# A change to a kernel

A Trainium2 kernel in raw Bass. Each change is traced through the code before it is run; then its result is given, and at the end why.

## The inputs

From the reference program:

~~~python
D_MODEL = 1024
BATCH = 1
SEQ = 512
DEPTH = 2
HEAD_DIM = 64
BLOCK = 128
A_Q_HEADS = 8
A_KV_HEADS = 2
A_WINDOW = 128
B_Q_HEADS = 8
B_KV_HEADS = 2
CMP_LEN = 32
CMP_STRIDE = 16
CMP_HIDDEN = 128
SLC_LEN = 64
N_SLC = 16
N_LOCAL_SLC = 2
B_WINDOW = 512
D_FF = 2816
CONV_WIDTH = 3
ROPE_THETA = 10000.0
EPS = 1e-6
TINY = 1e-30
A_WIDTH = A_Q_HEADS * HEAD_DIM
A_KV_WIDTH = A_KV_HEADS * HEAD_DIM
B_WIDTH = B_Q_HEADS * HEAD_DIM
B_KV_WIDTH = B_KV_HEADS * HEAD_DIM
N_NSA_GATES = 3 * B_Q_HEADS
IN_SIZES = (A_WIDTH, A_KV_WIDTH, A_KV_WIDTH,
            B_WIDTH, B_KV_WIDTH, B_KV_WIDTH, B_KV_WIDTH, B_KV_WIDTH, B_KV_WIDTH, B_KV_WIDTH,
            N_NSA_GATES, D_MODEL, D_MODEL)
IN_COLS = sum(IN_SIZES)
N_A_LAYERS = DEPTH // 2
N_B_LAYERS = DEPTH - N_A_LAYERS
DN_HEADS = 8
DN_HEAD_DIM = D_MODEL // DN_HEADS
DN_WIDTH = DN_HEADS * DN_HEAD_DIM
CONV_K = 4
DN_CHUNK = 64
DA_HEADS = 8
DA_HEAD_DIM = D_MODEL // (2 * DA_HEADS)
DA_V_DIM = 2 * DA_HEAD_DIM
Q_BLOCK = 128
def setup_inputs(seed=0):
    out = dict(first_inputs(seed))
    for name, value in second_inputs(seed + 1).items():
        if name != "x":
            out[name + "_2"] = value
    return out
def setup_inputs(seed=0):
    import zlib
    import numpy as np
    out = dict(_drawn_inputs(seed))
    spreads = {}
    factors = {'cmp_b1': 3.075,
     'ffn_conv_b': 3.242,
     'a_norm_w_2': 6.255,
     'b_lambda_2': 7.12,
     'b_subln_w_2': 6.424}
    for name, (base, spread) in spreads.items():
        noise = np.random.default_rng([zlib.crc32(name.encode()), seed]).standard_normal(out[name].shape)
        drawn = base * np.exp(spread * noise) if base else spread * noise
        out[name] = __import__('jax').numpy.asarray(drawn.astype(out[name].dtype))
    for name, factor in factors.items():
        out[name] = (out[name] * factor).astype(out[name].dtype)
    return out
~~~

## The kernel

This version passes the check below. Parts that the changes do not touch are left out, as marked.

~~~python
from contextlib import ExitStack, contextmanager
import math
import numpy as np
import concourse.bass as bass
from concourse import mybir
F32 = mybir.dt.float32
I32 = mybir.dt.int32
U32 = mybir.dt.uint32
F32R = mybir.dt.float32r
ALU = mybir.AluOpType
ACT = mybir.ActivationFunctionType
AX = mybir.AxisListType.X
P = 128
T = 512
NT = T // P
D = 1024
KD = D // P
LAYERS = 2
HD = 64
# ... lines 20 to 29 left out
SCALE = HD ** -0.5
# ... lines 31 to 36 left out
NG, EPG, NE = 4, 8, 32
JOBS = 48
# ... lines 39 to 59 left out
for _n, _w in (("ident", 128), ("ones", 128), ("perm", 128), ("tri", 128), ("causal", 128),
               ("band", 128), ("later", 128), ("cmp", 4 * NC), ("strictT", 128), ("levels", 7 * 128),
               ("invf", 1), ("eps", 1), ("lneps", 1), ("one", 1), ("iota8", 8), ("iota32", 32),
               ("places", 128), ("job", 1), ("rowid", 8)):
# ... lines 64 to 69 left out
class Sequence:
    def __init__(self, eng, settled, old, new, *channels):
        self.eng, self.settled, self.old, self.new = eng, settled, old, new
# ... lines 73 to 79 left out
    def step(self, mark=None, ch=None, inc=1):
        ch = ch or self.chief
        self.n[ch] = self.n.get(ch, 0) + inc
        if mark:
            self.new.marks[self.tag + mark] = {ch: (self.n[ch], [name for name, _ in self.loops])}
        return inc
    def note(self, mark):
        self.new.marks[self.tag + mark] = {ch: (n, [name for name, _ in self.loops])
# ... lines 88 to 105 left out
    def at(self, mark, of=None, back=None, first=False):
        counts = self.old.marks.get(self.tag + mark) or self.old.marks.get(mark)
        if counts is None:
            return 1
        ch = of or next(iter(counts))
        n, loops = counts[ch]
        return self.value(ch, n, [] if first else loops, back)
# ... lines 113 to 127 left out
    def loop(self, name, count):
        start = dict(self.n)
        self.eng.sem_inc(self.settled, 1)
# ... lines 131 to 139 left out
    def count_of(self, tile, low, high):
        self.eng.sem_inc(self.settled, 1)
        return self.eng.value_load(tile, min_val=low, max_val=high)
def build(nc, ins, out, old, new):
    ctx = ExitStack()
    with ctx:
        def sb(name, shape, dt=F32):
            return ctx.enter_context(nc.sbuf_tensor(name, shape, dt))
        def semaphore(name):
            return ctx.enter_context(nc.semaphore(name))
        pe_done, act_done, dve_done, pool_done = (semaphore(n) for n in ("pe_done", "act_done", "dve_done", "pool_done"))
        slot_used = semaphore("slot_used")
        weights_cast, weights_split = semaphore("weights_cast"), semaphore("weights_split")
        settled = semaphore("settled")
        const_in, positions_in, gains_in, small_in, result_out = (
            semaphore(n) for n in ("const_in", "positions_in", "gains_in", "small_in", "result_out"))
        x_in = [semaphore(f"x_in{k}") for k in range(KD)]
        rows_gathered, rows_scattered, rows_written = (
            [semaphore(f"{n}{i}") for i in range(2)] for n in ("rows_gathered", "rows_scattered", "rows_written"))
        rows_back = [semaphore(f"rows_back{t}") for t in range(NT)]
# ... lines 160 to 170 stand in the diff
            return const[:, CC[name][0]:CC[name][1]]
        ident, ones, perm = cc("ident"), cc("ones"), cc("perm")
        small = sb("small", [P, max(SM_COLS, S2_COLS)])
        scratch = sb("scratch", [P, 4, 8], I32)
        def s2(name):
            return small[:, S2[name][0]:S2[name][1]]
# ... lines 177 to 199 left out
        def take(*dims):
            n = int(np.prod(dims))
            start = used[0]
            used[0] += -(-n // 8) * 8
            assert used[0] <= ARENA, used[0]
            part = arena[:, start:start + n]
            if len(dims) > 1:
                letters = "abcd"[:len(dims)]
                part = part.rearrange(f"p ({' '.join(letters)}) -> p {' '.join(letters)}",
                                      **dict(zip(letters, dims)))
            return part
# ... lines 211 to 224 left out
        gate = take(NT, 24)
# ... lines 226 to 331 left out
        yt = ehigh[:, 8:12]
        y2 = ew[:, 0:8].rearrange("p (a b) c -> p a b c", b=2)
# ... lines 334 to 337 left out
        rc = take(24, NT)
        idx = take(JOBS)
        jobs = take(JOBS)
        jwork = take(1, NE + 8)
        place_hot, job_hot, chosen_of = take(2 * NT, P), take(2 * NT, JOBS), take(2 * NT, NE)
        spot = take(4, 2 * NT)
        sums_diag = place_hot[:, 0:NT]
# ... lines 345 to 350 stand in the diff
        sg = take(EFF)
        hs = take(EFF)
        hT_high, hT_low = take(4, P), take(4, P)
        ym = take(D)
        ew_r, ehigh_r = ([rounded(f"{name}_r{p}", part[:, p:p + 1])[:, 0] for p in range(SLOTS_JOB)]
# ... lines 356 to 360 left out
        hd = {m: nc.dram_tensor(f"rows_in_{m}", (T, D), F32, kind="Internal").ap() for m in ("m0", "m1")}
        yd = {m: nc.dram_tensor(f"rows_out_{m}", (2 * T, D), F32, kind="Internal").ap() for m in ("m0", "m1")}
# ... lines 363 to 390 left out
        def _(sp):
            seq = Sequence(sp, settled, old, new, "dma_const", "dma_pos", "dma_gains", "dma_x", "dma_out", "dma_small")
# ... lines 393 to 410 left out
            def fill(i0, i1):
                with sp.Fori(i0, i1) as i:
                    for r in range(R):
                        used(i, r)
                        sp.dma_start(ring[:, r, :], wstream[bass.ds(i * R + r, 1)]
                                     .rearrange("o p n -> (o p) n")).then_inc(slot_in[r], 16)
            def fill_experts(m):
# ... lines 418 to 420 left out
                def expert(job):
                    return sp.value_load(jobs[0:1, bass.ds(job, 1)].bitcast(I32), min_val=0, max_val=NE - 1)
                def load(p, src):
                    sp.dma_start(ew[:, p, :], src.rearrange("o p n -> (o p) n")).then_inc(expert_in[m][p], 16)
                def up_rows(e, k):
                    return w13[bass.ds(e * 8 + (m * NE * 8 + k), 1)]
                def down_rows(e, f):
                    return w2[bass.ds(e * 4 + (m * NE * 4 + f), 1)]
# ... lines 429 to 461 left out
        def _(pool):
            seq = Sequence(pool, settled, old, new, "pool", "dma_g0", "dma_g1", "dma_y0", "dma_y1")
            pool.sem_inc(pool_done, seq.step(inc=16))
# ... lines 465 to 470 left out
            for l in range(LAYERS):
                with seq.layer(l):
                    for n in range(16):
                        pool.wait_ge(act_done, seq.at(f"gates.d{n}"))
                        pool.tensor_tensor(big[:, n * T:(n + 1) * T], big[:, n * T:(n + 1) * T], rs, ALU.mult) \
                            .then_inc(pool_done, seq.step(f"gates.s{n}"))
            levels = cc("levels").rearrange("p (s c) -> p s c", s=7)
# ... lines 478 to 483 left out
            def broadcast_terms(g):
                if g:
                    pool.wait_ge(pe_done, seq.at(f"d{g - 1}.rows"))
                    pool.wait_ge(dve_done, seq.at(f"d{g - 1}.qd"))
                pool.tensor_tensor(chunks(tg_b[0]), four_times(cc("tri")), per_token(G, g), ALU.mult) \
# ... lines 489 to 517 left out
            def at(table):
                return bass.IndirectOffsetOnAxis(ap=table, axis=0)
            for m in ("m0", "m1"):
                pool.wait_ge(dve_done, seq.at(f"{m}.start"))
                pool.sem_inc(settled, 1)
# ... lines 523 to 535 left out
                def number(dst, table, job, numbered):
                    pool.sem_inc(settled, 1)
                    pool.tensor_copy(dst.bitcast(I32), table[:, bass.ds(job, 1)].bitcast(I32)).then_inc(numbered, 1)
                    pool.wait_ge(numbered, job + 1)
                    pool.sem_inc(settled, 1)
                def gather(job):
                    number(gidx, token_of, job, gather_number[mi])
                    pool.indirect_dma_start(out=xg, out_offset=None, in_=hd[m],
                                            in_offset=at(gidx.bitcast(U32)),
# ... lines 545 to 550 stand in the diff
                    pool.indirect_dma_start(out=yd[m], out_offset=at(sidx.bitcast(U32)),
                                            in_=ym, in_offset=None,
                                            bounds_check=2 * T - 1, oob_is_err=False) \
                        .then_inc(rows_scattered[mi], 16)
                gather(0)
                for job in range(2):
# ... lines 557 to 562 stand in the diff
                    gather(i + 3)
                    pool.wait_ge(rows_scattered[mi], i * 16 + 16)
                    scatter(i)
                pool.wait_ge(rows_scattered[mi], n * 16)
                scatter(last)
                pool.wait_ge(rows_gathered[mi], n * 16 + 48)
                pool.wait_ge(rows_scattered[mi], n * 16 + 16)
        @blk.tensor
        def _(pe):
            seq = Sequence(pe, settled, old, new, "pe", "slot", "split_pe")
            pe.sem_inc(pe_done, seq.step(inc=64))
            pe.sem_inc(slot_used, seq.step(ch="slot", inc=R))
            for mi in range(2):
                pe.sem_inc(expert_used[mi], SLOTS_JOB)
# ... lines 577 to 643 left out
            def idle_products(n, bank):
                for _ in range(n):
                    pe.matmul(psum[:, bank, :], ones, const[:, 0:512], start=True, stop=True)
# ... lines 647 to 681 left out
            for l in range(LAYERS):
              with seq.layer(l):
# ... lines 684 to 726 left out
                def gate_step(i):
                    n, k = i // KD, i % KD
                    if k == 0:
                        pe.wait_ge(act_done, seq.at(f"gates.d{n - 1}" if n else "tm.e3"))
# ... lines 731 to 733 left out
                    if k == KD - 1:
                        mm.then_inc(slot_used, seq.step(f"gates.t{n}", ch="slot"))
                def scores(p):
# ... lines 737 to 742 left out
                    for g in range(2):
                        rows = slice(HD * g, HD * g + HD)
                        q = {"A": fm[rows, QA + j], "cmp": fm[rows, QB + j]}.get(kind, turned_q[rows, j])
                        keys = kcp[rows, g, :] if kind == "cmp" else \
                            keys_r[rows, KEYS[kind], kts[0] * P:(kts[-1] + 1) * P]
# ... lines 748 to 781 left out
                pe.wait_ge(act_done, seq.at("n1.col"))
# ... lines 783 to 879 left out
            for n in range(4, 24):
                for k in range(KD):
                    dn_step(n, k)
                if n == 4:
                    pe.wait_ge(dve_done, seq.at("ab.g"))
                    pe.matmul(psum[:, 5, 0:32], cc("tri"), bg[:, G, :], start=True, stop=True)
# ... lines 886 to 889 left out
            def four(bank, lhsT, rhs, mark):
# ... lines 891 to 893 left out
                mm.then_inc(pe_done, seq.step(mark))
            def turn4(bank, src, mark):
# ... lines 896 to 898 left out
                mm.then_inc(pe_done, seq.step(mark))
            def prepare(g, i):
# ... lines 901 to 910 left out
                elif i == 2:
# ... lines 912 to 914 left out
                    pe.matmul(psum[:, 7, :], ones, tg_b[1], start=True, stop=True).then_inc(pe_done, seq.step(f"d{g}.rows"))
# ... lines 916 to 1017 left out
            def experts(m, xsrc):
# ... lines 1019 to 1021 left out
                for k in range(KD):
# ... lines 1023 to 1027 left out
                    if k == 3:
# ... lines 1029 to 1033 left out
                        mm.then_inc(pe_done, seq.step(f"{m}.rc"))
# ... lines 1035 to 1050 left out
                pe.matmul(psum[:, 1, 0:NT * NE], cc("strictT"), flat(rt[2]), start=True, stop=False)
# ... lines 1052 to 1057 left out
                pe.matmul(psum[0:1, 3, 0:JOBS], jwork[0:JOBS, 0, NE:NE + 1], ident[0:JOBS, 0:JOBS], start=True, stop=True) \
                    .then_inc(pe_done, seq.step(f"{m}.jrow"))
                idle_products(5, 2)
                for n in range(2 * NT):
                    if n % NT == 0:
                        pe.wait_ge(dve_done, seq.at(f"{m}.hot{n // NT}"))
                    mm = pe.matmul(psum[:, 0, 0:JOBS], place_hot[:, n, :], job_hot[:, n, :],
# ... lines 1065 to 1077 left out
                def turn_h():
                    for f in range(4):
                        mm = pe.transpose(psum[:, hidden_b, f * P:(f + 1) * P], hs[:, f * P:(f + 1) * P], ident)
                    mm.then_inc(hidden_turned[mi], 1)
# ... lines 1082 to 1086 left out
                                     [ehigh_r[p][:, c], ew_r[p][:, c]], k == 0, k == KD - 1)
                    mm.then_inc(expert_used[mi], 1)
                def down(p, f, value):
                    pe.wait_ge(expert_split[mi], value)
                    for half in range(2):
                        c = slice(half * 512, (half + 1) * 512)
# ... lines 1093 to 1099 stand in the diff
                pe.wait_ge(rows_high[mi], 1)
                pe.wait_ge(rows_low[mi], 1)
                for k in range(KD):
                    if k == 6:
                        pe.wait_ge(rows_gathered[mi], 48)
                        turn_x()
                    up(k, k, k + 1)
                with pe.Fori(0, last) as i:
# ... lines 1108 to 1117 left out
                    pe.wait_ge(hidden_high[mi], i + 1)
                    pe.wait_ge(hidden_low[mi], i + 1)
                    pe.wait_ge(output_out[mi], i + 1)
# ... lines 1121 to 1124 left out
                pe.wait_ge(hidden_high[mi], n)
                pe.wait_ge(hidden_low[mi], n)
                pe.wait_ge(output_out[mi], n)
# ... lines 1128 to 1132 left out
                idle_products(5, 6)
# ... lines 1134 to 1136 left out
                for t in range(NT):
                    pe.wait_ge(dve_done, seq.at(f"{m}.yt{t}"))
                    for k in range(KD - 1):
                        mm = pe.transpose(psum[:, k, t * P:(t + 1) * P], yt[:, t, k * P:(k + 1) * P], ident)
# ... lines 1141 to 1146 left out
                for t in range(NT):
                    mm = pe.transpose(psum[:, 0, t * P:(t + 1) * P], yt[:, t, (KD - 1) * P:KD * P], ident)
# ... lines 1149 to 1152 left out
            pe.sem_inc(settled, 1)
# ... lines 1154 to 1221 left out
            def wo2_step(r, k):
                pe.wait_ge(dve_done, seq.at(f"oo.lo{k}"))
                pe.sem_inc(settled, 1)
# ... lines 1225 to 1271 left out
            pe.sem_inc(settled, 1)
# ... lines 1273 to 1285 left out
        def _(act):
            seq = Sequence(act, settled, old, new, "act", "dma_h0", "dma_h1", "dma_b0", "dma_b1", "dma_b2", "dma_b3", "cast", "stream_act")
            seq.step(ch="stream_act", inc=R)
            act.sem_inc(act_done, seq.step(inc=64))
            for mi in range(2):
                act.sem_inc(output_out[mi], 1)
# ... lines 1292 to 1297 left out
            def cast_weights(passed_over=0):
# ... lines 1299 to 1301 left out
                act.activation(highs[:, r % HIGHS, :], ring[:, r, :], ACT.Copy) \
                    .then_inc(weights_cast, seq.step(ch="cast"))
                seq.step(ch="stream_act")
            def high(stage, k, dst, src):
                act.wait_ge(dve_done, seq.at(f"{stage}.h{k}"))
                act.activation(dst[:, k, :], src[:, k, :], ACT.Copy) \
                    .then_inc(act_done, seq.step(f"{stage}.hi{k}"))
            def highs_of(stage, dst, src):
                for k in range(KD):
                    act.activation(dst[:, k, :], src[:, k, :], ACT.Copy) \
# ... lines 1312 to 1314 left out
            def first_weights(high):
                for dst in high:
                    r, value = seq.arrival("stream_act")
                    act.wait_ge(slot_in[r], value)
                    act.activation(dst, ring[:, r, :], ACT.Copy) \
                        .then_inc(weights_cast, seq.step(ch="cast"))
                    seq.step(ch="stream_act")
            def highs_and_squares(stage, arrived, gain):
                for k in range(KD):
                    arrived(k)
                    act.activation(oab8_r[:, k, :], x[:, k, :], ACT.Copy, scale=gain[:, k:k + 1]) \
                        .then_inc(act_done, seq.step(f"{stage}.hi{k}"))
                    act.activation(sq[:, k, :], x[:, k, :], ACT.Square).then_inc(act_done, seq.step(f"{stage}.sq{k}"))
            def rstd(stage, div=D, eps="eps", bank=7):
# ... lines 1329 to 1332 left out
                act.activation(rs, rs, ACT.Exp, scale=-0.5).then_inc(act_done, seq.step(f"{stage}.rs"))
# ... lines 1334 to 1336 left out
            for l in range(LAYERS):
              with seq.layer(l):
# ... lines 1339 to 1354 left out
                for r in range(2, NFM):
# ... lines 1356 to 1361 left out
                    if r == 3:
                        act.wait_ge(pe_done, seq.at("n1.cols"))
                        act.activation(token_rs, psum[:, 7, 0:NT], ACT.Copy).then_inc(act_done, seq.step())
                        act.activation(minus_token_rs, psum[:, 7, 0:NT], ACT.Copy, scale=-1.0) \
                            .then_inc(act_done, seq.step("n1.col"))
# ... lines 1367 to 1385 left out
                def exps(p):
# ... lines 1387 to 1390 left out
                    for g in range(2):
# ... lines 1392 to 1395 left out
                        act.activation(pbuf[:, u, 0:width(p)], psum[:, u, 0:width(p)], ACT.Exp, bias=c[:, 1, :],
                                       scale=SCALE, accum_out=c[:, 2, :]).then_inc(act_done, seq.step(f"h{p}.e"))
                def evict(p):
# ... lines 1399 to 1406 left out
                    act.activation(dst, src, ACT.Copy).then_inc(act_done, seq.step(f"h{p}.t"))
# ... lines 1408 to 1416 left out
                for t in (3, 0, 1, 2):
                    act.activation(values[:, :, t, :], psum[:, 4 + t, 0:3 * P].rearrange("p (b c) -> p b c", b=3), ACT.Copy,
                                   scale=token_rs[:, t:t + 1]).then_inc(act_done, seq.step())
                    act.activation(gate[:, t, :], psum[:, 4 + t, GATE_C:TM_COLS], ACT.Exp, scale=minus_token_rs[:, t:t + 1]) \
                        .then_inc(act_done, seq.step(f"tm.e{t}"))
                for p in range(0, NP, 2):
# ... lines 1423 to 1430 left out
                    if p % 4 == 2:
                        n = p // 4
                        act.wait_ge(slot_used, seq.at(f"gates.t{n}"))
                        act.activation(big[:, n * T:(n + 1) * T], psum[:, 7, :], ACT.Copy) \
                            .then_inc(act_done, seq.step(f"gates.d{n}"))
# ... lines 1436 to 1446 left out
                def gates_on(r):
                    act.wait_ge(pool_done, seq.at(f"gates.s{r}"))
                    act.wait_ge(pool_done, seq.at(f"gates.s{8 + r}"))
# ... lines 1450 to 1458 left out
                for r in range(8):
# ... lines 1460 to 1464 left out
                    act.activation(y[:, r, :], psum[:, r % 4, :], ACT.Copy).then_inc(act_done, seq.step(f"out.d{r}"))
# ... lines 1466 to 1518 left out
            def da_high(k):
                act.wait_ge(act_done, seq.at(f"m0.x{k}"))
                act.activation(sq3_r[:, k, :], x[:, k, :], ACT.Copy).then_inc(act_done, seq.step(f"xda.hi{k}"))
            def layer_norm(stage, which, sq_, rs_, banks=(7, 6)):
# ... lines 1523 to 1527 left out
                act.activation(rs_, psum[:, banks[1], :], ACT.Ln, bias=cc("lneps"), scale=1.0 / D) \
                    .then_inc(act_done, seq.step())
                act.wait_ge(act_done, seq.so_far())
                act.activation(rs_, rs_, ACT.Exp, scale=-0.5).then_inc(act_done, seq.step(f"{stage}.rs"))
                for k in range(KD):
                    if k == 4 and stage in ROUTED:
                        act.wait_ge(pe_done, seq.at(f"{ROUTED[stage]}.rc"))
                        act.activation(s2("ab")[:, 0:NT + 36], psum[:, 5, 0:NT + 36], ACT.Copy)                             .then_inc(act_done, seq.step(f"{stage}.rc"))
                    act.wait_ge(dve_done, seq.at(f"{stage}.n{k}"))
                    act.activation(x[:, k, :], x[:, k, :], ACT.Identity, bias=norm_rows[:, 2 * which + 1, k:k + 1],
                                   scale=norm_rows[:, 2 * which, k:k + 1]).then_inc(act_done, seq.step(f"{stage}.x{k}"))
# ... lines 1539 to 1542 left out
            for k in range(KD):
                act.wait_ge(dve_done, seq.at(f"L{LAYERS - 1}.n4.x{k}"))
                act.activation(xh[:, k, :], x[:, k, :], ACT.Copy).then_inc(act_done, seq.step(f"xdn.hi{k}"))
            def decay_terms():
# ... lines 1547 to 1554 left out
                act.activation(sc[:, 2, :], sc[:, 1, :], ACT.Exp, scale=-1.0).then_inc(act_done, seq.step())
                act.wait_ge(act_done, seq.so_far())
                act.activation(sc[:, 2, :], sc[:, 2, :], ACT.Ln, bias=cc("one")).then_inc(act_done, seq.step("ab.sp"))
            act.wait_ge(dve_done, seq.at("dn.zeros"))
            def dn_out(n):
                act.wait_ge(slot_used, seq.at(f"dn.t{n}"))
                if n >= 24:
                    act.activation(z_of(n - 24), psum[:, DN_BANK[n], :], ACT.Copy).then_inc(act_done, seq.step(f"dn.d{n}"))
                else:
                    if n >= 4:
                        act.wait_ge(dve_done, seq.at(f"dn.v{n - 4}"))
                    act.activation(U3[:, n % 4, 3:T + 3], psum[:, DN_BANK[n], :], ACT.Copy) \
# ... lines 1567 to 1583 left out
            def norm_scale(which):
                logs_and_exponentials()
                for m in which:
                    act.wait_ge(pe_done, seq.at(f"nq{m}.ss"))
                    act.activation(norm_sq[m % 4], psum[:, norm_bank(m), :], ACT.Ln, bias=cc("eps")) \
                        .then_inc(act_done, seq.step(f"nq{m}.ln"))
                act.wait_ge(act_done, seq.so_far())
                for m in which:
                    act.activation(norm_sq[m % 4], norm_sq[m % 4], ACT.Exp, scale=-0.5) \
                        .then_inc(act_done, seq.step(f"nq{m}.rs"))
            for n in range(24):
# ... lines 1595 to 1605 left out
                if n == 6:
                    act.wait_ge(pe_done, seq.at("ab.gc"))
                    act.activation(bg[:, GC, :], psum[:, 5, 0:32], ACT.Copy).then_inc(act_done, seq.step("ab.gcc"))
# ... lines 1609 to 1620 left out
            def level_out(g, lev):
# ... lines 1622 to 1624 left out
                act.activation(T1_b[lev % 2], psum[:, 0, :], ACT.Copy).then_inc(act_done, seq.step(f"d{g}.Ts{lev}"))
            def new_values(g, t):
# ... lines 1627 to 1629 left out
                act.activation(vn_b, psum[:, 3, 0:P], ACT.Copy).then_inc(act_done, seq.step(f"d{g}.vn{t}"))
# ... lines 1631 to 1633 left out
            def out_log(g):
# ... lines 1635 to 1637 left out
                act.activation(osq_b, psum[:, 1, :], ACT.Ln, bias=cc("eps"), scale=1.0 / P) \
                    .then_inc(act_done, seq.step(f"d{g}.ln"))
            def out_scale(g):
                act.wait_ge(act_done, seq.at(f"d{g}.ln"))
                act.activation(osq_b, osq_b, ACT.Exp, scale=-0.5).then_inc(act_done, seq.step(f"d{g}.ors"))
            def zo_hi(g):
                act.wait_ge(dve_done, seq.at(f"d{g}.z"))
                act.activation(zo_high[g], z_of(g), ACT.Copy).then_inc(act_done, seq.step(f"zo.hi{g}"))
# ... lines 1646 to 1698 left out
            def experts(m, which):
# ... lines 1700 to 1703 left out
                rows = hd[m].rearrange("(t p) d -> p t d", p=P)
                for i in range(8):
                    t, half, c = i // 2, i % 2, i // 4
                    act.wait_ge(pe_done, seq.at(f"{m}.tm{i}"))
                    act.activation(htm[:, t, 512 * half:512 * half + 512], psum[:, 4 + i % 4, :], ACT.Copy) \
                        .then_inc(act_done, seq.step(f"{m}.h{i}"))
                    if i % 4 == 3:
                        act.wait_ge(act_done, seq.at(f"{m}.h{i}"))
                        act.dma_start(rows[:, 2 * c:2 * c + 2], htm[:, 2 * c:2 * c + 2]) \
                            .then_inc(rows_written[c], seq.step(f"{m}.hd{c}", ch=f"dma_h{c}", inc=16))
                act.wait_ge(dve_done, seq.at(f"{m}.d"))
                act.activation(rc[:, 9, :], rc[:, 8, :], ACT.Exp).then_inc(act_done, seq.step(f"{m}.e2"))
# ... lines 1716 to 1720 left out
                def cast(p, landed):
                    act.wait_ge(expert_in[mi][p], landed)
                    act.activation(ehigh_r[p], ew[:, p, :], ACT.Copy).then_inc(expert_cast[mi], 1)
                def rows_out(job):
                    act.wait_ge(rows_turned[mi], job + 1)
                    act.activation(xT_high_r.rearrange("p k c -> p (k c)"), psum[:, 0:2, :].rearrange("p b c -> p (b c)"),
                                   ACT.Copy).then_inc(rows_high[mi], 1)
                def silu(used):
                    act.wait_ge(expert_used[mi], used)
                    act.activation(sg, psum[:, 2, :], ACT.Silu).then_inc(gate_silu[mi], 1)
                def hidden_out(job):
                    act.wait_ge(hidden_turned[mi], job + 1)
                    act.activation(hT_high_r.rearrange("p f c -> p (f c)"), psum[:, 6, :], ACT.Copy) \
                        .then_inc(hidden_high[mi], 1)
# ... lines 1735 to 1741 stand in the diff
                for c in range(KD + AHEAD):
                    if c == 6:
                        rows_out(0)
                    cast(c, 16)
                silu(SLOTS_JOB + KD)
# ... lines 1747 to 1760 left out
                rows = yd[m].rearrange("(c t p) d -> t p c d", p=P, c=2)
                for t in range(NT):
                    act.dma_start(y2[:, t], rows[t]).then_inc(rows_back[t], seq.step(f"{m}.y2{t}", ch=f"dma_b{t}", inc=16))
# ... lines 1764 to 1766 left out
                for t in range(NT):
                    act.wait_ge(dve_done, seq.at(f"{m}.yt{t}"))
                    act.activation(sq4[:, 0:2, :].rearrange("p a t -> p (a t)"), yt[:, t, :], ACT.Copy,
                                   accum_out=rc[:, 0, t:t + 1]).then_inc(act_done, seq.step(f"{m}.sy{t}"))
# ... lines 1771 to 1775 left out
            act.sem_inc(settled, 1)
            for half in range(2):
# ... lines 1778 to 1780 left out
                for t in range(NT):
                    act.activation(vda[:, t, 512 * half:512 * half + 512], psum[:, 4 * half + t, :], ACT.Copy) \
# ... lines 1783 to 1785 left out
            def qk_out(r):
# ... lines 1787 to 1789 left out
                act.activation(dst[:, hd_, :], psum[:, bank, :], ACT.Copy).then_inc(act_done, seq.step(f"qk.d{r}"))
# ... lines 1791 to 1796 left out
            def exps2(u):
# ... lines 1798 to 1802 left out
                for s_ in range(2):
                    act.activation(pda[:, 2 * (u % 3) + s_, 0:w], psum[:, 2 * (u % 2) + s_, 0:w], ACT.Exp,
                                   bias=c[:, 2 + s_:3 + s_], scale=SCALE, accum_out=c[:, 4 + s_:5 + s_]) \
                        .then_inc(act_done, seq.step(f"a{u}.e"))
            def head_out(hd_):
                act.wait_ge(pe_done, seq.at(f"a{4 * hd_ + 3}.o"))
                act.activation(oda[:, hd_, :], psum[:, 6, :], ACT.Copy).then_inc(act_done, seq.step())
                act.activation(osq[:, hd_, :], psum[:, 6, :], ACT.Square).then_inc(act_done, seq.step(f"dan.sq{hd_}"))
                seq.note(f"dan.in{hd_}")
            def head_log(hd_):
                act.wait_ge(pe_done, seq.at(f"dan.ss{hd_}"))
                act.activation(osq[:, hd_, :], psum[:, 6, :], ACT.Ln, bias=cc("eps"), scale=1.0 / P) \
                    .then_inc(act_done, seq.step(f"dan.ln{hd_}"))
            def head_exp(hd_):
                act.wait_ge(act_done, seq.at(f"dan.ln{hd_}"))
                act.activation(osq[:, hd_, :], osq[:, hd_, :], ACT.Exp, scale=-0.5) \
                    .then_inc(act_done, seq.step(f"dan.rs{hd_}"))
            def head_high(hd_):
                act.wait_ge(dve_done, seq.at(f"dan.o{hd_}"))
                act.activation(kda_r[hd_], oda[:, hd_, :], ACT.Copy).then_inc(act_done, seq.step(f"oo.hi{hd_}"))
# ... lines 1823 to 1825 left out
            for u in range(NU):
# ... lines 1827 to 1832 left out
                act.activation(ptd[:, u % 2, 0:w], psum[:, 4, 0:w], ACT.Copy).then_inc(act_done, seq.step(f"a{u}.t"))
# ... lines 1834 to 1857 left out
        def _(dve):
            seq = Sequence(dve, settled, old, new, "dve", "split", "stream_dve")
            seq.step(ch="stream_dve", inc=R)
            dve.sem_inc(dve_done, seq.step(inc=64))
# ... lines 1862 to 1911 left out
            def make_angles():
# ... lines 1913 to 1917 left out
                dve.tensor_scalar(ang, pf, cc("invf"), None, ALU.mult).then_inc(dve_done, seq.step())
# ... lines 1919 to 2187 left out
            def rows(v, n=NT):
                return v.unsqueeze(1).to_broadcast([P, n, v.shape[1]])
            def across(v, w):
                return v.unsqueeze(2).to_broadcast([P, v.shape[1], w])
            def chunks(v):
                return v.rearrange("p (t c) -> p t c", c=P)
            def step(*args, mark=None, op=None):
                op(*args).then_inc(dve_done, seq.step(mark))
                dve.wait_ge(dve_done, seq.so_far())
# ... lines 2197 to 2270 left out
            def beta_rows(g):
                dve.wait_ge(act_done, seq.at(f"d{g}.dec"))
                dve.wait_ge(pe_done, seq.at(f"d{g}.rows"))
# ... lines 2274 to 2284 left out
            def first_level(g):
# ... lines 2286 to 2288 left out
                dve.tensor_tensor(chunks(X_b[g % 3]), rows(ident), chunks(K0_b), ALU.subtract) \
                    .then_inc(dve_done, seq.step())
                dve.wait_ge(pe_done, seq.at(f"d{g}.K0T"))
                dve.tensor_tensor(chunks(M_b[g % 2]), rows(ident), chunks(psum[:, 6, :]), ALU.subtract) \
# ... lines 2293 to 2383 left out
            def fold_router(m, which):
                w, weighed = router[:, int(m[1])], rs2[:, 0:KD * 36].rearrange("p (k c) -> p k c", c=36)
                step(weighed, w, across(norm_rows[:, 2 * which + 1, :], 36), ALU.mult, op=dve.tensor_tensor)
# ... lines 2387 to 2389 left out
                step(w, w, across(norm_rows[:, 2 * which, :], 36), ALU.mult, op=dve.tensor_tensor, mark=f"fold{m}")
# ... lines 2391 to 2404 left out
            def experts(m):
                dve.wait_ge(pe_done, seq.at(f"{m}.lk{KD - 1}"))
                dve.wait_ge(act_done, seq.at({"m0": "l0.rc", "m1": "l1.rc"}[m]))
# ... lines 2408 to 2412 left out
                TT, TS, STT = dve.tensor_tensor, dve.tensor_scalar, dve.scalar_tensor_tensor
                gl, el = lg[:, :, 0:NG], lg[:, :, NG:NG + NE]
                def col(i):
                    return rc[:, i, :]
# ... lines 2417 to 2420 left out
                reduce(col(0), gl, ALU.max)
                step(g0, gl, across(col(0), NG), ALU.subtract, op=TT, mark=f"{m}.ge")
                step(g2, gl, across(col(0), NG), ALU.is_equal, op=TT)
                step(g2, g2, rows(cc("iota8")[:, 0:NG]), ALU.mult, op=TT)
                reduce(col(3), g2, ALU.max)
                step(g2, g2, across(col(3), NG), ALU.is_equal, op=TT)
                step(g3, g2, 1.0, BIG, ALU.subtract, ALU.mult, op=TS)
                dve.wait_ge(act_done, seq.at(f"{m}.gx"))
                reduce(col(1), g1, ALU.add)
                dve.reciprocal(col(2), col(1)).then_inc(dve_done, seq.step())
# ... lines 2431 to 2433 left out
                for v, op in ((g2, ALU.mult), (g3, ALU.add)):
                    step(groups(rt[4]), groups(el if op == ALU.mult else rt[4]),
                         v.unsqueeze(3).to_broadcast([P, NT, NG, EPG]), op, op=TT)
                for c in range(2):
                    oh = rt[c]
                    reduce(col(4 + c), rt[4], ALU.max)
                    step(oh, rt[4], across(col(4 + c), NE), ALU.is_equal, op=TT)
                    step(oh, oh, rows(cc("iota32")), ALU.mult, op=TT)
                    reduce(col(6 + c), oh, ALU.max)
                    step(oh, oh, across(col(6 + c), NE), ALU.is_equal, op=TT)
# ... lines 2444 to 2447 left out
                step(rt[2], rt[0], rt[1], ALU.add, op=TT, mark=f"{m}.chosen")
                so_far = rt[4]
                dve.tensor_copy(so_far[:, 0, :], rt[2][:, 0, :]).then_inc(dve_done, seq.step())
                step(so_far[:, 1, :], rt[2][:, 0, :], rt[2][:, 1, :], ALU.add, op=TT)
                step(so_far[:, 2, :], so_far[:, 1, :], rt[2][:, 2, :], ALU.add, op=TT)
                step(so_far[:, 3, :], so_far[:, 2, :], rt[2][:, 3, :], ALU.add, op=TT, mark=f"{m}.sums")
                step(col(8), col(5), col(4), ALU.subtract, op=TT, mark=f"{m}.d")
                dve.wait_ge(pe_done, seq.at(f"{m}.count"))
                count, n_jobs, ends, starts = (psum[:, 2, 0:NE], *(rt[5][:, q, :] for q in range(3)))
                step(n_jobs, count, 1.0, None, ALU.is_ge, op=TS)
# ... lines 2458 to 2460 left out
                before, of_job = jwork[0:JOBS, 0, 0:NE], jwork[0:JOBS, 0, NE:NE + 1]
                step(before, ends[0:JOBS, :], cc("job")[0:JOBS], None, ALU.is_le, op=TS)
                reduce(of_job, before, ALU.add)
                step(of_job, of_job, float(NE - 1), None, ALU.min, op=TS, mark=f"{m}.jcol")
                step(rnd[:, 1:2], ends[:, NE - 1:NE], -1.0, None, ALU.add, op=TS)
                step(rnd[:, 0:1].bitcast(I32), rnd[:, 1:2], op=dve.tensor_copy)
                dve.wait_ge(pe_done, seq.at(f"{m}.jrow"))
                step(jobs[0:1].bitcast(I32), psum[0:1, 3, 0:JOBS], op=dve.tensor_copy, mark=f"{m}.rnd")
                dve.wait_ge(pe_done, seq.at(f"{m}.rank"))
                step(starts, ends, n_jobs, ALU.subtract, op=TT)
                rank = psum[:, 1, 0:NT * NE].rearrange("p (t c) -> p t c", c=NE)
                rk, job, whole, pos = (spot[:, q, :] for q in range(4))
# ... lines 2473 to 2477 left out
                step(chosen_of, rows(starts, 2 * NT), rt_all[:, 0:2 * NT], ALU.mult, op=TT)
                reduce(job, chosen_of, ALU.add)
                step(whole, rk, float(P), None, ALU.is_ge, op=TS)
                for n in (2, 3):
                    step(whole, rk, float(n * P), whole, ALU.is_ge, ALU.add, op=STT)
                dve.tensor_tensor(job, job, whole, ALU.add).then_inc(dve_done, seq.step())
                dve.scalar_tensor_tensor(pos, whole, -float(P), rk, ALU.mult, ALU.add).then_inc(dve_done, seq.step())
                dve.wait_ge(dve_done, seq.so_far())
                step(job_hot, rows(cc("places")[:, 0:JOBS], 2 * NT), across(job, JOBS), ALU.is_equal, op=TT)
                step(job_hot, job_hot, across(cc("rowid"), JOBS), ALU.mult, op=TT)
                for c in range(2):
                    half = slice(NT * c, NT * c + NT)
                    step(place_hot[:, half], rows(cc("places")), across(pos[:, half], P), ALU.is_equal, op=TT,
                         mark=f"{m}.hot{c}")
                dve.wait_ge(act_done, seq.at(f"{m}.e2"))
                step(col(10), col(9), 1.0, None, ALU.add, op=TS)
                dve.reciprocal(col(11), col(10)).then_inc(dve_done, seq.step())
                dve.wait_ge(dve_done, seq.so_far())
                step(col(12), col(2), col(11), ALU.mult, op=TT)
                step(col(13), col(12), col(9), ALU.mult, op=TT)
                dve.wait_ge(pe_done, seq.at(f"{m}.numbers"))
                step(idx, psum[:, 0, 0:JOBS], 0.0, float(1 << 20), ALU.is_equal, ALU.mult, op=TS)
                step(idx, psum[:, 0, 0:JOBS], -1.0, idx, ALU.add, ALU.add, op=STT)
                step(token_of, idx, float(T), -float(T), ALU.is_ge, ALU.mult, op=TS)
                step(token_of, token_of, idx, ALU.add, op=TT)
                dve.tensor_copy(token_of.bitcast(I32), token_of).then_inc(dve_done, seq.step())
                dve.tensor_copy(idx.bitcast(I32), idx).then_inc(dve_done, seq.step(f"{m}.idx"))
                dve.wait_ge(dve_done, seq.so_far())
                last = seq.count_of(rnd[0:1, 0:1].bitcast(I32), LAST_MIN, LAST_MAX)
# ... lines 2507 to 2512 stand in the diff
                def rows_rest(job):
                    dve.wait_ge(rows_high[mi], job + 1)
                    TT(xT_low_r.rearrange("p k c -> p (k c)"), psum[:, 0:2, :].rearrange("p b c -> p (b c)"),
                       xT_high_r.rearrange("p k c -> p (k c)").bitcast(F32), ALU.subtract).then_inc(rows_low[mi], 1)
                def gated(job):
                    dve.wait_ge(gate_silu[mi], job + 1)
                    TT(hs, sg, psum[:, 3, :], ALU.mult).then_inc(hidden_made[mi], 1)
                def hidden_rest(job):
                    dve.wait_ge(hidden_high[mi], job + 1)
                    TT(hT_low_r.rearrange("p f c -> p (f c)"), psum[:, 6, :],
                       hT_high_r.rearrange("p f c -> p (f c)").bitcast(F32), ALU.subtract).then_inc(hidden_low[mi], 1)
# ... lines 2524 to 2529 stand in the diff
                with dve.Fori(0, last) as i:
                    for t in range(SLOTS_JOB):
                        if t == 3:
                            hidden_rest(i)
                        if t == 8:
# ... lines 2535 to 2537 left out
                hidden_rest(last)
                meet(f"{m}.back")
                def row_sums(t):
                    dve.wait_ge(act_done, seq.at(f"{m}.sy{t}"))
                    dve.tensor_scalar(sums_diag[:, t, :], ident, rc[:, 0, t:t + 1], 1.0 / ALPHA, ALU.mult, ALU.mult) \
# ... lines 2543 to 2551 stand in the diff
                    if k < KD:
                        dve.wait_ge(pe_done, seq.at(f"{m}.f{k}"))
                        add_mix(m, k, psum[:, k % (KD - 1), :])
                    if k == 0:
                        row_sums(NT - 1)
# ... lines 2557 to 2573 left out
            def maxima2(u):
# ... lines 2575 to 2578 left out
                dve.tensor_tensor(banks[:, :, w - P:w], banks[:, :, w - P:w], rows(cc("causal"), 2), ALU.add) \
# ... lines 2580 to 2636 left out
def constants():
# ... lines 2638 to 2671 left out
    put("places", i[None, :])
    put("job", i[:, None])
# ... lines 2674 to 2777 left out
~~~

## The check

Each version is built for the chip and then run in the instruction-level simulator with its race detector on. The run must end, and the outputs must be finite and agree with the reference within bounds. A version can fail by a data race, a semaphore race, a deadlock, NaN or inf, wrong values, a read of memory that it has not written, or a refusal by the build. The simulator fills memory that was never written with NaN and refuses most reads of bytes that still belong to an earlier tile.

## Change 1, to the kernel above

~~~diff
--- before.py
+++ after.py
@@ -160,11 +160,11 @@
         slot_in = [semaphore(f"slot_in{r}") for r in range(R)]
         expert_in = [[semaphore(f"expert_in{m}_{p}") for p in range(SLOTS_JOB)] for m in range(2)]
         (expert_used, expert_cast, expert_split, rows_turned, rows_high, rows_low, gate_silu, hidden_made,
-         hidden_turned, hidden_high, hidden_low, output_out, gather_number, scatter_number) = (
+         hidden_turned, hidden_high, hidden_low, output_out, gather_number, scatter_number, gate_number) = (
             [semaphore(f"{n}{m}") for m in range(2)]
             for n in ("expert_used", "expert_cast", "expert_split", "rows_turned", "rows_high", "rows_low",
                       "gate_silu", "hidden_made", "hidden_turned", "hidden_high", "hidden_low", "output_out",
-                      "gather_number", "scatter_number"))
+                      "gather_number", "scatter_number", "gate_number"))
         psum = ctx.enter_context(nc.psum_tensor("psum", [P, 8, 512], F32))
         const = sb("const", [P, CC_COLS])
         def cc(name):
@@ -345,6 +345,8 @@
         token_of = chosen_of.rearrange("p n e -> p (n e)")[:, 0:JOBS]
         gidx = take(1)
         sidx = take(1)
+        gate_col = take(1)
+        gate_of = take(JOBS)
         rnd = take(4)
         xg = take(D)
         xT_high, xT_low = take(KD, P), take(KD, P)
@@ -545,6 +547,7 @@
                                             bounds_check=T - 1, oob_is_err=False) \
                         .then_inc(rows_gathered[mi], 16)
                 def scatter(job):
+                    pool.tensor_copy(gate_col, gate_of[:, bass.ds(job, 1)]).then_inc(gate_number[mi], 1)
                     number(sidx, idx, job, scatter_number[mi])
                     pool.wait_ge(output_out[mi], job + 2)
                     pool.sem_inc(settled, 1)
@@ -557,6 +560,7 @@
                     pool.wait_ge(rows_turned[mi], job + 1)
                     pool.wait_ge(rows_gathered[mi], job * 16 + 32)
                     gather(job + 1)
+                pool.wait_ge(dve_done, seq.at(f"{m}.gate"))
                 with pool.Fori(0, last) as i:
                     pool.wait_ge(rows_turned[mi], i + 3)
                     pool.wait_ge(rows_gathered[mi], i * 16 + 64)
@@ -1093,7 +1097,12 @@
                         mm = product(psum[:, down_b[half], :], [hT_high_r[:, f, :], hT_low_r[:, f, :]],
                                      [ehigh_r[p][:, c], ew_r[p][:, c]], f == 0, f == 3)
                     mm.then_inc(expert_used[mi], 1)
-                idle_products(8, 7)
+                pe.wait_ge(dve_done, seq.at(f"{m}.ghot"))
+                for c in range(2 * NT):
+                    mm = pe.matmul(psum[:, 6, 0:JOBS], place_hot[:, c, :], job_hot[:, c, :],
+                                   start=(c == 0), stop=(c == 2 * NT - 1))
+                mm.then_inc(pe_done, seq.step(f"{m}.gates"))
+                idle_products(4, 7)
                 pe.wait_ge(rows_gathered[mi], 32)
                 turn_x()
                 idle_products(2, 7)
@@ -1735,7 +1744,8 @@
                 def result_out(job, used):
                     act.wait_ge(expert_used[mi], used)
                     act.wait_ge(rows_scattered[mi], job * 16 + 16)
-                    act.activation(ym, psum[:, 4:6, :].rearrange("p b c -> p (b c)"), ACT.Copy) \
+                    act.wait_ge(gate_number[mi], job + 1)
+                    act.activation(ym, psum[:, 4:6, :].rearrange("p b c -> p (b c)"), ACT.Copy, scale=gate_col) \
                         .then_inc(output_out[mi], 1)
                 act.wait_ge(rows_written[0], seq.at(f"{m}.hd0"))
                 act.wait_ge(rows_written[1], seq.at(f"{m}.hd1"))
@@ -2507,6 +2517,10 @@
                 n = last + 1
                 meet(f"{m}.ex")
                 mi = int(m[1])
+                dve.sem_inc(settled, 1)
+                step(job_hot, rows(cc("places")[:, 0:JOBS], 2 * NT), across(job, JOBS), ALU.is_equal, op=TT)
+                step(job_hot, job_hot, across(rc[:, 12:14, :].rearrange("p c t -> p (c t)"), JOBS), ALU.mult, op=TT,
+                     mark=f"{m}.ghot")
                 def split(p, value):
                     dve.wait_ge(expert_cast[mi], value)
                     TT(ew_r[p], ew[:, p, :], ehigh_r[p].bitcast(F32), ALU.subtract).then_inc(expert_split[mi], 1)
@@ -2524,6 +2538,9 @@
                 for c in range(KD + AHEAD):
                     if c == 6:
                         rows_rest(0)
+                    if c == 2:
+                        dve.wait_ge(pe_done, seq.at(f"{m}.gates"))
+                        dve.tensor_copy(gate_of, psum[:, 6, 0:JOBS]).then_inc(dve_done, seq.step(f"{m}.gate"))
                     split(c, c + 1)
                 gated(0)
                 rows_rest(1)
@@ -2543,9 +2560,7 @@
                         .then_inc(dve_done, seq.step(f"{m}.dg{t}"))
                 for t in range(NT):
                     dve.wait_ge(rows_back[t], seq.at(f"{m}.y2{t}"))
-                    step(yt[:, t, :], y2[:, t, 0, :], col(12)[:, t:t + 1], None, ALU.mult, op=TS)
-                    dve.scalar_tensor_tensor(yt[:, t, :], y2[:, t, 1, :], col(13)[:, t:t + 1], yt[:, t, :],
-                                                  ALU.mult, ALU.add).then_inc(dve_done, seq.step(f"{m}.yt{t}"))
+                    TT(yt[:, t, :], y2[:, t, 0, :], y2[:, t, 1, :], ALU.add).then_inc(dve_done, seq.step(f"{m}.yt{t}"))
                     if t:
                         row_sums(t - 1)
                 for k in range(KD + 2):
~~~

### Trace

1. Hunks in order.
 - Semaphores: adds the pair `gate_number`, one per router `mi`.
 - Arena: adds `gate_col = take(1)` and `gate_of = take(JOBS)`.
 - Pool `scatter`: adds a copy `gate_of[:, job]` to `gate_col`, incrementing `gate_number[mi]`.
 - Pool: adds a wait on `{m}.gate` before the `Fori`.
 - PE: replaces 8 idle products by a wait on `{m}.ghot`, 8 matmuls into `psum[:, 6, 0:48]`, mark `{m}.gates`, and 4 idle products.
 - ACT `result_out`: adds a wait `gate_number >= job + 1` and `scale=gate_col`.
 - DVE after `meet(f"{m}.ex")`: rebuilds `job_hot`, multiplied by rc rows 12 and 13.
 - DVE prologue at c == 2: copies bank 6 to `gate_of`, mark `{m}.gate`.
 - DVE tail: two gated operations become one sum of the two `y2` halves.

2. Space. `take` rounds to 8 words, so `take(1)` costs 8 and `take(48)` costs 48: 56 words, 224 bytes per partition. ARENA and the running total are left out, so the sum cannot be formed. The printed semaphore lists are below the 256 on the core, of which some are reserved, even with two more, for any plausible R.

3. DVE rebuild. Is `job` still the job index per token? It is `spot[:, 1, :]`, finished by `dve.tensor_tensor(job, job, whole, ALU.add)` with a wait, and no printed line writes it again. Old readers of `job_hot` are the PE numbering matmuls; DVE passed `dve.wait_ge(pe_done, seq.at(f"{m}.numbers"))` before this overwrite. The rc slice `rc[:, 12:14, :]` flattens as (c t), 8 values. Index n of `place_hot`, `job_hot` and `rt_all[:, 0:2 * NT]` is also c*NT + t. Row 12 comes from `col(2)*col(11)` and row 13 from `col(12)*col(9)`, both through `step`, which waits. Each [P, 8] becomes [P, 8, 48] by `across`. Order and shapes agree.

4. PE matmuls. `lhsT = place_hot[:, c, :]` is [128 tokens, 128 places] and `rhs = job_hot[:, c, :]` is [128, 48]. The sum over 8 terms gives, for place p and job j, the gate of the one token-choice there, and 0 where no token sits. Is `place_hot` intact? Its alias `sums_diag` is written only by `row_sums`, in the tail after `meet(f"{m}.back")`. `token_of` aliases `chosen_of`, not this. Output is 192 bytes in one bank; `start` is on c == 0 only, so the bits of bank 6 are cleared once.

5. Bank 6 neighbours. Earlier, ACT reads `psum[:, 4 + i % 4, :]` into `htm`, so i = 2 and 6 use bank 6. The replaced idle products wrote bank 7, used by i = 3 and 7, at this place. The new group also waits for `ghot`, issued after DVE's `meet(f"{m}.ex")`. The body of `meet` is left out. Separately, ACT waits on `rows_written` before its casts, and the DMAs behind those follow its own wait on `{m}.h{i}`. Pool gathers from those rows too. Nothing printed leaves the bank open.
 Afterwards `turn_h` overwrites bank 6 for job 0. The printed consumer chain is `gated` incrementing `hidden_made`, then the turn. `gated(0)` comes after the c == 2 copy on DVE, whose queue is strict FIFO. The wait line in front of `turn_h` is left out, but the turn needs `hs`. `hidden_out` on ACT reads later still. No collision is visible.

6. Start-up cycle? DVE does `split(0)`, `split(1)`, then waits for `{m}.gates`. PE needs only `ghot` for that, which DVE issued before any split; PE's first `up` comes after the group. Pool's wait on `{m}.gate` stands after gather(2), which needs `rows_turned >= 2`, and that comes at PE k == 6 of job 0. DVE has by then passed c == 2. No cycle.

7. Steady-state cycle? ACT's `result_out(i)` now needs Pool to begin `scatter(i)`, and Pool first needs `rows_turned >= i + 3`, i.e. job i+2 turned. Does PE turn job i+2 only after `down(i)`'s output? The lines 1108 to 1117 are left out. Printed evidence: prologue `turn_x` for job 1 is inside `up` of job 0. Job i+2's gather is issued one Pool trip earlier.
 For i = 0: Pool waits `rows_turned >= 3` and `rows_gathered >= 64` (16 initial plus gathers 0, 1, 2), then gather(3), then `rows_scattered >= 16`, the initial value, then the gate copy giving `gate_number` 1. PE's wait for `hidden_high >= 1` and `output_out >= 1` follows the left-out part, and DVE's prologue order `gated(0)`, `rows_rest(1)` shows the next rows are handled once an `up` ends. This suggests `up(i+1)` with its turn precedes `down(i)`. Even if the turn followed `down(i)`, it would not itself need `output_out` of i unless a hidden line waits for it.
 Middle i = 5: the copy gives 6, ACT waits for 6. PE's `output_out >= 6` needs results 0 to 4 only. Last: Pool waits `rows_scattered >= n*16`, met by scatter(last-1); the copy gives last+1; ACT goes; Pool's wait for `last + 2` closes. No printed cycle.

8. `gate_col` overwrite. Can Pool write job+1's gate while ACT still reads job's? `scatter(job)` contains `pool.wait_ge(output_out[mi], job + 2)`, and `output_out` starts at 1, so result `job` is complete before Pool goes on. The next copy is in the next `scatter`. This closes it. The opposite direction closes by `act.wait_ge(gate_number[mi], job + 1)`; only Pool increments that semaphore, once per job.

9. The new Pool copy has no `settled` increment in front, unlike `number`. It is an engine copy with dynamic offset between SBUF tensors, its source is complete since `{m}.gate`, and no wait must fall between register load and use. What `settled` is for is not shown by the printed lines; some risk remains. Across routers, rewriting `gate_of` in m1 follows all m0 outputs, hence all its copies.

10. Operands. `scale=gate_col` is [P, 1] fp32; ACT already takes `scale=token_rs[:, t:t + 1]` with Copy. Pool touches only SBUF. The DVE sum has both `y2` inputs at partition 0.

11. Tail. Removed lines read `col(12)` and `col(13)` and waited only on DVE itself. `rows_back[t]` is kept and mark `{m}.yt{t}` stays on the final write. Scaling before scatter gives g1*y1 + g2*y2, as before up to rounding. Each choice has its own row of `yd`, and its place carries that choice's gate. Empty places are scattered out of bounds and dropped.

12. Weighing. The riskiest new access is the single `gate_col`, closed by `output_out >= job + 2` in the preceding scatter. Residual doubts are the arena total, the hidden PE loop order and the missing `settled` step; none shows a fault. The forecast is a pass.

Verdict before the run: it passes the check (chance of passing: 79 in 100).

### Result

The version passed the check. It also gave the right result on a Trainium2 chip.

## Why change 1 passed

A near version failed with a data race:

~~~text
PsumBankConflict: PSUM bank conflict (core 0): DVE READ(psum) and the earlier PE WRITE(psum) both use PSUM bank 7, partitions 0-31, and nothing orders them: the earlier instruction is PE instruction #8869 and engine DVE is only synchronized with PE instructions through #8856.
Prior Instruction I-12126 :  PE Matmult out=[dt.float32@psum_set+3584:[[4096, 128], [1, 512]]] in=[dt.float32@const_set:[[2225, 128], [1, 512]], dt.float32@const_set+128:[[2225, 128], [1, 128]]] start_tensor_calc=True stop_tensor_calc=True tile_size=(128, 128) tile_position=(0, 0) 
[cut]
~~~

From that version to this one:

~~~diff
--- before.py
+++ after.py
@@ -1098,9 +1098,8 @@
                                      [ehigh_r[p][:, c], ew_r[p][:, c]], f == 0, f == 3)
                     mm.then_inc(expert_used[mi], 1)
-                for n in range(2 * NT):
-                    if n == 0:
-                        pe.wait_ge(dve_done, seq.at(f"{m}.ghot"))
-                    mm = pe.matmul(psum[:, 7, 0:JOBS], place_hot[:, n, :], job_hot[:, n, :],
-                                   start=(n == 0), stop=(n == 2 * NT - 1))
+                pe.wait_ge(dve_done, seq.at(f"{m}.ghot"))
+                for c in range(2 * NT):
+                    mm = pe.matmul(psum[:, 6, 0:JOBS], place_hot[:, c, :], job_hot[:, c, :],
+                                   start=(c == 0), stop=(c == 2 * NT - 1))
                 mm.then_inc(pe_done, seq.step(f"{m}.gates"))
                 idle_products(4, 7)
@@ -2542,5 +2541,5 @@
                     if c == 2:
                         dve.wait_ge(pe_done, seq.at(f"{m}.gates"))
-                        dve.tensor_copy(gate_of, psum[:, 7, 0:JOBS]).then_inc(dve_done, seq.step(f"{m}.gate"))
+                        dve.tensor_copy(gate_of, psum[:, 6, 0:JOBS]).then_inc(dve_done, seq.step(f"{m}.gate"))
                     split(c, c + 1)
                 gated(0)
~~~

The place most easily broken is the bank that holds the gate sums between the PE group and DVE's read at `c == 2`. DVE waits only for `{m}.gates`, which is incremented by the last of the 8 matmuls. `idle_products(4, 7)` follows that at once on PE with no wait, and each product writes all 512 columns of bank 7.

In the near version the group and the copy used `psum[:, 7, 0:JOBS]`. The message names a DVE read of bank 7 and a PE write at `psum_set+3584`, which is 7 × 512, with `const` as both operands: the shape of an idle product. DVE is synchronized with PE only through #8856, while the write is #8869. #8856 is likely the group's last instruction.

Here both lines use `psum[:, 6, 0:JOBS]`, so the idle products share no bank with the read. The diff also renames the loop variable from `n` to `c`. PE's later waits, such as `pe.wait_ge(hidden_high[mi], n)`, read `n`, but the line that sets it is left out, and the message does not concern it. The printed next writer of bank 6 is the hidden transpose, which needs `hs`. `gated(0)` makes `hs` after the copy on DVE's in-order queue, though PE's wait before `turn_h` is left out.

The deciding rule is a skill page's: PSUM must be guarded by bank and quadrant between engines. The message applies it. On the chip such an overlap raises a collision error; the near version on the chip is not run. In the kernel before change 1, `idle_products(8, 7)` conflicted with nothing because no gate sum was read from bank 7.

The trace in hindsight. The forecast was right. Step 5 decided it: it places the gate copy before `gated(0)` and so before bank 6 is written again. Step 5 looked at bank 7 only for the removed products and never set the idle products after the group, `idle_products(4, 7)` and then `idle_products(2, 7)`, against DVE's read, which is the near version's fault. Step 12 named `gate_col` as riskiest instead. Step 5's `meet` and wait before `turn_h`, step 7's loop order, step 9's `settled` and step 2's arena total rested on left-out lines or a guess. The pass settles all of these for this build and the simulated run, and the right result on the chip agrees.

To carry over. When a PSUM result is added in front of filler matmuls on the same engine, compare the filler's bank with the bank the other engine reads after its wait: a semaphore on the last real matmul orders nothing issued after it.
